# A change to a kernel

A Trainium2 kernel in Tile. Each change is traced through the code before it is run; then its result is given, and at the end why.

## The inputs

From the reference program:

~~~python
D_MODEL = 2048
BATCH = 1
SEQ = 512
DEPTH = 1
ATTN_HEAD_DIM = 64
D_ATTN = D_MODEL // 2
N_ATTN_HEADS = D_ATTN // ATTN_HEAD_DIM
ROT_DIM = ATTN_HEAD_DIM // 4
ROPE_THETA = 500000.0
DILATED_PATTERNS = ((128, 1), (512, 4), (2048, 16))
ATTN_BLOCK = 128
SSM_HEAD_DIM = 64
D_SSM = D_MODEL // 2
N_SSM_HEADS = D_SSM // SSM_HEAD_DIM
SSM_GROUPS = 4
SSM_STATE = 128
CONV_WIDTH = 4
SSD_CHUNK = 128
D_CONV = D_SSM + 2 * SSM_GROUPS * SSM_STATE
DT_MIN = 1e-3
DT_MAX = 1e-1
D_MIX = D_ATTN + D_SSM
D_IN = 3 * D_ATTN + D_SSM + D_CONV + N_SSM_HEADS
N_MEM = 256
N_CROSS_HEADS = 4
CROSS_HEAD_DIM = 128
D_CROSS = N_CROSS_HEADS * CROSS_HEAD_DIM
D_FF = 4 * D_MODEL
EPS = 1e-6
kernel_name = "hymba_ssd_dilated_attn_memxattn_sqrelu"
_drawn_inputs = setup_inputs
def setup_inputs(seed: int = 0) -> dict:
    key = jax.random.key(seed)
    ks = jax.random.split(key, 26)
    f32 = jnp.float32
    def nrm(k, shape, scale):
        return jax.random.normal(k, shape, f32) * scale
    def gain(k, shape):
        return 1.0 + 0.02 * jax.random.normal(k, shape, f32)
    dt0 = jnp.exp(jax.random.uniform(ks[9], (DEPTH, N_SSM_HEADS), f32, math.log(DT_MIN), math.log(DT_MAX)))
    return {
        "x": nrm(ks[0], (BATCH, SEQ, D_MODEL), 1.0),
        "mem": nrm(ks[1], (BATCH, N_MEM, D_MODEL), 1.0),
        "positions": jnp.broadcast_to(jnp.arange(SEQ, dtype=jnp.int32), (BATCH, SEQ)),
        "g_mix": gain(ks[2], (DEPTH, D_MODEL)),
        "w_in": nrm(ks[3], (DEPTH, D_MODEL, D_IN), D_MODEL ** -0.5),
        "g_q": gain(ks[4], (DEPTH, ATTN_HEAD_DIM)),
        "g_k": gain(ks[5], (DEPTH, ATTN_HEAD_DIM)),
        "g_attn_out": gain(ks[6], (DEPTH, D_ATTN)),
        "conv_w": nrm(ks[7], (DEPTH, CONV_WIDTH, D_CONV), CONV_WIDTH ** -0.5),
        "conv_b": nrm(ks[8], (DEPTH, D_CONV), 0.02),
        "dt_bias": dt0 + jnp.log(-jnp.expm1(-dt0)),
        "a_log": jnp.log(jax.random.uniform(ks[10], (DEPTH, N_SSM_HEADS), f32, 1.0, 16.0)),
        "d_skip": 1.0 + 0.1 * jax.random.normal(ks[11], (DEPTH, N_SSM_HEADS), f32),
        "g_ssm_out": gain(ks[12], (DEPTH, D_SSM)),
        "w_out": nrm(ks[13], (DEPTH, D_MIX, D_MODEL), D_MIX ** -0.5),
        "g_cross": gain(ks[14], (DEPTH, D_MODEL)),
        "g_mem": gain(ks[15], (DEPTH, D_MODEL)),
        "w_cq": nrm(ks[16], (DEPTH, D_MODEL, D_CROSS), D_MODEL ** -0.5),
        "w_ckv": nrm(ks[17], (DEPTH, D_MODEL, 2 * D_CROSS), D_MODEL ** -0.5),
        "g_cq": gain(ks[18], (DEPTH, CROSS_HEAD_DIM)),
        "g_ck": gain(ks[19], (DEPTH, CROSS_HEAD_DIM)),
        "w_co": nrm(ks[20], (DEPTH, D_CROSS, D_MODEL), D_CROSS ** -0.5),
        "g_mlp": gain(ks[21], (DEPTH, D_MODEL)),
        "w_up": nrm(ks[22], (DEPTH, D_MODEL, D_FF), D_MODEL ** -0.5),
        "w_down": nrm(ks[23], (DEPTH, D_FF, D_MODEL), D_FF ** -0.5),
    }
def setup_inputs(seed=0):
    import zlib
    import numpy as np
    out = dict(_drawn_inputs(seed))
    spreads = {}
    factors = {'g_q': 5.86,
     'g_k': 5.041,
     'g_attn_out': 5.111,
     'conv_b': 3.896,
     'g_ssm_out': 5.409,
     'g_cross': 8.0,
     'g_mem': 8.0,
     'g_cq': 8.0,
     'g_ck': 8.0,
     'g_mlp': 10.027}
    for name, (base, spread) in spreads.items():
        noise = np.random.default_rng([zlib.crc32(name.encode()), seed]).standard_normal(out[name].shape)
        drawn = base * np.exp(spread * noise) if base else spread * noise
        out[name] = jnp.asarray(drawn.astype(out[name].dtype))
    for name, factor in factors.items():
        out[name] = (out[name] * factor).astype(out[name].dtype)
    return out
~~~

## The kernel

This version passes the check below. Parts that the changes do not touch are left out, as marked.

~~~python
from contextlib import ExitStack
import numpy as np
import concourse.bass as bass
import concourse.tile as tile
from concourse import mybir
from concourse._compat import with_exitstack
F32 = mybir.dt.float32
F32R = mybir.dt.float32r
I32 = mybir.dt.int32
AF = mybir.ActivationFunctionType
OP = mybir.AluOpType
AX = mybir.AxisListType
S = 512
D = 2048
NT = 4
NK = 16
NH = 16
FF = 8192
FCH = 1024
EPS = 1e-6
MAGIC = 12582912.0
TWO_PI = 2.0 * np.pi
C_COL, C_ID, C_TRI, C_FREQ, C_SEL, C_ROW, C_MASK = 0, 192, 320, 448, 456, 472, 640
# ... lines 24 to 26 left out
def pack_vectors(inputs):
# ... lines 28 to 38 left out
    for name in ("g_q", "g_k", "dt_bias", "a_log"):
        n = inputs[name].shape[1]
        c[:, o:o + n] = inputs[name]
        o += n
    c[:, C_ID:C_ID + 128] = np.eye(128, dtype=np.float32)
    for col, dblk in enumerate((3, 2, 1, 0)):
        dist = dblk * 128 + i[:, None] - i[None, :]
        n = (((dist >= 0) & (dist <= 128)).astype(np.float64)
             + ((dist >= 0) & (dist % 4 == 0)) + ((dist >= 0) & (dist % 16 == 0)))
        c[:, C_MASK + col * 128:C_MASK + (col + 1) * 128] = np.where(n > 0, -np.log(np.maximum(n, 1)), 1e30)
    c[:, C_TRI:C_TRI + 128] = i[:, None] <= i[None, :]
    c[:, C_FREQ:C_FREQ + 8] = (500000.0 ** (-2.0 * np.arange(8) / 16.0)).astype(np.float32)
    c[:32, C_SEL:C_SEL + 16] = np.concatenate([np.eye(16), np.eye(16)])
    return c
def pack_rows(w, n):
    k, m = w.shape
    return np.ascontiguousarray(w.reshape(k // 256, 2, 128, m // n, n).transpose(3, 0, 2, 1, 4))
# ... lines 56 to 61 stand in the diff
    return {
        "vec": pack_vectors(inputs),
        "x": np.ascontiguousarray(inputs["x"][0]),
        "xT": np.ascontiguousarray(inputs["x"][0].T),
        "memT": np.ascontiguousarray(inputs["mem"][0].T.reshape(8, 2, 128, 256).transpose(0, 2, 1, 3)),
        "pos": np.ascontiguousarray(inputs["positions"][0].reshape(4, 128).T),
        "wqk": pack_rows(w[:, :2048], 512),
        "wv0": pack_rows(v[:, :320], 320),
        "wv1": pack_rows(v[:, 320:640], 320),
        "wv2": pack_rows(v[:, 640:], 400),
        "wzx": pack_cols(w[:, 3072:6144]),
        "wout": pack_rows(inputs["w_out"][0], 512),
# ... lines 74 to 95 stand in the diff
        return pp.tile([128, 512], F32, name=tag, tag=tag, bufs=MMB if tag == "mm" else 8 - MMB)
    def h3(ap, a):
        return ap.rearrange("p (a b) -> p a b", a=a)
    act.preload_act_table_set("natural_log_exp_and_others")
    cst = cp.tile([128, C_COLS], F32, name="cst")
    nc.sync.dma_start(cst[:, :C_ID], vec[:, :C_ID])
    ident = cst[:, C_ID:C_ID + 128]
    nmask = cst[:, C_MASK:C_MASK + 512]
# ... lines 104 to 109 stand in the diff
    for name, n in COL_VECTORS + (("w0", 16), ("w1", 16), ("w2", 16), ("w3", 16), ("d_skip", 8)):
        cols[name] = cst[:, o:o + n]
        o += n
    c_mix, c_cross, c_mem, c_mlp = (cols[n] for n in ("g_mix", "g_cross", "g_mem", "g_mlp"))
    c_attn, c_ssm, c_ck, c_cb, dsk = (cols[n] for n in ("g_attn_out", "g_ssm_out", "g_ck", "conv_b", "d_skip"))
# ... lines 115 to 117 left out
    def rsqrt(dst, ssq, n):
        w = ssq.shape[1]
        v, y, t = small(w, "v"), small(w, "y"), small(w, "t")
        dve.tensor_scalar(v, ssq, 1.0 / n, EPS, op0=OP.mult, op1=OP.add)
        act.activation(y, v, AF.Ln)
        act.activation(y, y, AF.Exp, scale=-0.5)
        dve.tensor_tensor(t, y, y, OP.mult)
        dve.scalar_tensor_tensor(t, t, -0.5, v, op0=OP.mult, op1=OP.mult)
        dve.scalar_tensor_tensor(dst, t, 1.5, y, op0=OP.add, op1=OP.mult)
# ... lines 127 to 130 left out
        act.activation(y, y, AF.Exp, scale=-0.5)
# ... lines 132 to 135 left out
    def split(src, w=512):
        hi, lo = big(F32R), big(F32R)
        act.activation(hi[:, :w], src, AF.Copy)
        dve.tensor_tensor(lo[:, :w], src, hi[:, :w].bitcast(F32), OP.subtract)
        return hi, lo
    def split_scaled(ps, col, w=512):
        hi, lo = big(F32R), big(F32R)
        act.activation(hi[:, :w], ps, AF.Copy, scale=col)
        dve.scalar_tensor_tensor(lo[:, :w], ps, col, hi[:, :w].bitcast(F32), op0=OP.mult, op1=OP.subtract)
        return hi, lo
    def load(src):
        a, n = src.shape[1], src.shape[2]
        raw = wp.tile([128, 1024], F32, name="wr", tag="wr", bufs=WR)[:, :a * n]
# ... lines 149 to 159 stand in the diff
        pe.matmul(ps, l[0], r[1], start=False, stop=False)
        pe.matmul(ps, l[1], r[0], start=False, stop=stop)
    def gemm_rows(acts, w, nt=NT, ahead=(), hooks=None):
        n, nk = w.shape[3], 2 * w.shape[0]
        ps = [bank("mm") for _ in range(nt)]
# ... lines 165 to 171 stand in the diff
                for t in range(nt):
                    ts = slice(t * 128, t * 128 + 128)
                    mm3(ps[t][:, :n], (acts[k + kk][0][:, ts], acts[k + kk][1][:, ts]),
                        (wh[:, kk, :], wl[:, kk, :]), k + kk == 0, k + kk == nk - 1)
        return ps
    def gemm_cols(acts, w):
        ps = bank("mm")
        nk = len(acts)
        for k in range(0, nk, 8):
            wh, wl = weights(w[k // 8])
            for kk in range(8):
                mm3(ps, (wh[:, kk, :], wl[:, kk, :]), acts[k + kk], k + kk == 0, k + kk == nk - 1)
        return ps
    def transposes(dst, srcs):
        for i, src in enumerate(srcs):
            pe.transpose(dst[:, i * 128:i * 128 + src.shape[0]], src, ident)
    def token_sums(sq, nt):
        p, s = bank(), small(nt, "ts")
        for t in range(nt):
# ... lines 191 to 212 stand in the diff
            act.activation(xt_raw[d], xt_raw[d], AF.Square)
            if d:
                dve.tensor_tensor(xt_raw[0], xt_raw[0], xt_raw[d], OP.add)
        for step in rope_steps[i]:
            step()
        if i == 6:
            act.activation(aneg, aneg, AF.Exp)
# ... lines 220 to 230 stand in the diff
    cqs = cp.tile([128, 1], F32, name="cqs")
    freq = cst[:, C_FREQ:C_FREQ + 8]
    ang, red, jk, sn, cs, zz = (small(32, n) for n in ("ang", "red", "jk", "sn", "cs", "zz"))
    def ts(out_, in_, a, b=None, op0=OP.mult, op1=OP.add):
        if b is None:
            return lambda: dve.tensor_scalar(out_, in_, a, None, op0=op0)
        return lambda: dve.tensor_scalar(out_, in_, a, b, op0=op0, op1=op1)
    def stt(out_, in0, sc, in1, op0=OP.mult, op1=OP.add):
        return lambda: dve.scalar_tensor_tensor(out_, in0, sc, in1, op0=op0, op1=op1)
    def tt(out_, in0, in1, op=OP.mult):
        return lambda: dve.tensor_tensor(out_, in0, in1, op)
    def cpy(out_, in_):
        return lambda: dve.tensor_copy(out_, in_)
    r_ = [ts(cqs, cols["g_cq"], 128.0 ** -0.5), ts(gq_b, gq_b, -(64.0 ** -0.5)), cpy(pos_f, pos_i),
# ... lines 245 to 253 left out
    p1 = 6.28125
    p2 = float(np.round((TWO_PI - p1) * 2.0 ** 21) / 2.0 ** 21)
    p3 = float(TWO_PI - p1 - p2)
    r_ += [stt(ang, jk, -pc, ang) for pc in (p1, p2, p3)]
    r_ += [ts(ang, ang, 0.25), tt(zz, ang, ang), ts(sn, zz, 1.0 / 362880.0)]
    r_ += [stt(sn, sn, cf, zz, OP.add, OP.mult) for cf in (-1.0 / 5040.0, 1.0 / 120.0, -1.0 / 6.0)]
    r_ += [stt(sn, sn, 1.0, ang, OP.add, OP.mult), ts(cs, zz, -1.0 / 3628800.0)]
    r_ += [stt(cs, cs, cf, zz, OP.add, OP.mult) for cf in (1.0 / 40320.0, -1.0 / 720.0, 1.0 / 24.0, -0.5)]
    r_ += [ts(cs, cs, 1.0, op0=OP.add)]
    for _ in range(2):
        r_ += [tt(zz, sn, sn), stt(sn, sn, 2.0, cs, OP.mult, OP.mult), ts(cs, zz, -2.0, 1.0)]
    r_ += [cpy(rope_c[:, :, i, :], h3(cs, 4)) for i in range(2)]
    r_ += [ts(rope_s[:, :, 0, :], h3(sn, 4), -1.0), cpy(rope_s[:, :, 1, :], h3(sn, 4))]
    n_ = -(-len(r_) // 6)
# ... lines 268 to 287 stand in the diff
            dve.tensor_tensor(q3, q3, g_b[:, None, :].to_broadcast([128, 8, 64]), OP.mult)
            q4 = q3[:, :, 0:16].rearrange("p h (a b) -> p h a b", a=2)
            ta, tb = small(128, "ta"), small(128, "tb")
            ta4 = ta.rearrange("p (h a b) -> p h a b", h=8, a=2)
            tb4 = tb.rearrange("p (h a b) -> p h a b", h=8, a=2)
            dve.tensor_tensor(ta4, q4, rope_c[:, t, None, :, :].to_broadcast([128, 8, 2, 8]), OP.mult)
            for i in range(2):
                dve.tensor_tensor(tb4[:, :, i, :], q4[:, :, 1 - i, :],
                                  rope_s[:, t, None, i, :].to_broadcast([128, 8, 8]), OP.mult)
            dve.tensor_tensor(q4, ta4, tb4, OP.add)
        for j in range(4):
            p = bank()
            transposes(p, [qn[t][:, j * 128:j * 128 + 128] for t in range(NT)])
            o = big()
# ... lines 302 to 310 left out
    for h0, nh, w in ((0, 5, wv0), (5, 5, wv1), (10, 6, wv2)):
        ps = gemm_rows(hT, w[0])
# ... lines 313 to 321 left out
    u, s1, z1, p1t = small(64, "u"), small(64, "s1"), small(64, "z1"), small(64, "p1")
    act.activation(u, dtrf, AF.Abs)
    act.activation(u, u, AF.Exp, scale=-1.0)
# ... lines 325 to 329 left out
    for kk in (17, 15, 13, 11, 9, 7, 5, 3):
        dve.scalar_tensor_tensor(p1t, p1t, 1.0 / kk, z1, op0=OP.add, op1=OP.mult)
    dve.scalar_tensor_tensor(p1t, p1t, 1.0, s1, op0=OP.add, op1=OP.mult)
# ... lines 333 to 359 left out
    O = []
    def attention(j):
        PT = {}
        for a in range(2):
            hs = slice(64 * a, 64 * a + 64)
            nmx, den = small(4, "nmx"), small(4, "den")
            P = []
            for t in range(NT):
# ... lines 368 to 374 left out
                act.activation(b[:, :n], b[:, :n], AF.Exp, scale=-1.0, bias=nmx[:, t:t + 1],
                               accum_out=den[:, t:t + 1])
            rd = small(4, "rd")
# ... lines 378 to 403 left out
        act.activation(e, src, AF.Exp, scale=-1.0)
        act.activation(e, e, AF.Ln, bias=onec)
        act.activation(e, e, AF.Exp, scale=-1.0)
        return e
    def conv(ps, ci):
        b, r_ = big(), big()
        dve.tensor_tensor(r_, ps, rb, OP.mult)
        act.activation(b, r_, AF.Identity, bias=c_cb[:, ci:ci + 1], scale=c_cw[3][:, ci:ci + 1])
        for s in range(1, 4):
            dve.scalar_tensor_tensor(b[:, s:], r_[:, :512 - s], c_cw[3 - s][:, ci:ci + 1], b[:, s:],
                                     op0=OP.mult, op1=OP.add)
# ... lines 415 to 417 left out
    BT, CT, BS, CB = {}, {}, {}, {}
    for j in range(8):
        attention(j)
        g = j // 2
        if j % 2 == 0:
# ... lines 423 to 428 stand in the diff
        BS[g] = big()
        act.activation(BS[g][:, :384], p[:, :384], AF.Copy)
        p = bank()
        for c in range(4):
            cs_ = slice(c * 128, c * 128 + 128)
            pe.matmul(p[:, cs_], BT[g][:, cs_], CT[g][:, cs_], start=True, stop=True)
        CB[g] = big()
        dve.tensor_tensor(h3(CB[g], 4), h3(p, 4), tri[:, None, :].to_broadcast([128, 4, 128]), OP.mult)
    def norm_cols(tiles, cols_, n):
        acc = None
        for b in tiles:
            q = big()
            act.activation(q, b, AF.Square)
            if acc is None:
                acc = q
            else:
                dve.tensor_tensor(acc, acc, q, OP.add)
        p = bank()
        pe.matmul(p, ones, acc, start=True, stop=True)
        r = rsqrt_bank(p, n)
# ... lines 449 to 454 stand in the diff
        zt = big()
        dve.tensor_tensor(zt, zp, rb, OP.mult)
        e = silu_gate(zt)
# ... lines 458 to 464 stand in the diff
        dve.tensor_tensor(v4(xdd[:, :384], 3), v4(p[:, :384], 3),
                          ddt[:, 0:3, 2 * j:2 * j + 2, None].to_broadcast([128, 3, 2, 64]), OP.mult)
        st = bank()
# ... lines 468 to 474 stand in the diff
                o = c * 128 + a * 64
                dve.scalar_tensor_tensor(H[:, o:o + 64], H[:, o - 128:o - 64], cdec[:, c, 2 * j + a:2 * j + a + 1],
                                         st[:, o:o + 64], op0=OP.mult, op1=OP.add)
        Wt, Ce = [], []
        for a in range(2):
# ... lines 480 to 489 stand in the diff
                    act.activation(w[:, cs_], bc[:, cs_], AF.Relu, bias=acs[:, c, h:h + 1], scale=-1.0)
                else:
                    dve.tensor_scalar(w[:, cs_], bc[:, cs_], acs[:, c, h:h + 1], 0.0, op0=OP.subtract, op1=OP.min)
            act.activation(w, w, AF.Exp, scale=-1.0 if a == 0 else 1.0)
            dve.tensor_tensor(w, w, CB[g], OP.mult)
            Wt.append(w)
            Ce.append(ce)
        y = bank()
        for c in range(4):
            cs_ = slice(c * 128, c * 128 + 128)
            for a in range(2):
                o = c * 128 + a * 64
                pe.matmul(y[64 * a:64 * a + 64, cs_], xd[:, o:o + 64], Wt[a][:, cs_], start=True, stop=c == 0)
            for a in range(2):
                o = c * 128 + a * 64
                if c:
                    pe.matmul(y[64 * a:64 * a + 64, cs_], H[:, o - 128:o - 64], Ce[a][:, cs_], start=False, stop=True)
        dve.scalar_tensor_tensor(xt, xt, dsk[:, j:j + 1], y, op0=OP.mult, op1=OP.add)
        dve.tensor_tensor(xt, xt, zt, OP.mult)
        return xt
    Y = []
    prev = None
    for j in range(9):
        if j < 8:
            xt = conv(gemm_cols(hT, wzx[8 + j]), j)
            zp = gemm_cols(hT, wzx[j])
        if prev:
            Y.append(ssd(j - 1, *prev))
            if j % 2 == 0:
# ... lines 519 to 632 stand in the diff
            transposes(p, [P[h, t][:, m * 128:m * 128 + 128] for t in range(NT)])
            b = big()
            if m:
                act.activation(b, p, AF.Copy)
# ... lines 637 to 679 stand in the diff
    import concourse.bacc as _bacc
    from concourse.bass_utils import run_bass_kernel_spmd as _run
    nc = _bacc.Bacc("TRN2", target_bir_lowering=False, num_devices=1)
    arrays, args = {}, []
    packed = pack({k: np.asarray(v) for k, v in inputs.items()})
    for name in _ARRAYS:
        a = packed[name]
        arrays[f"in_{name}_dram"] = a
        args.append(nc.dram_tensor(f"in_{name}_dram", a.shape, mybir.dt.from_np(a.dtype), kind="ExternalInput").ap())
    args.append(nc.dram_tensor("out_0_dram", (1, S, D), F32, kind="ExternalOutput").ap())
# ... lines 690 to 693 left out
~~~

## The check

Each version is built for the chip and then run in the instruction-level simulator with its race detector on. The run must end, and the outputs must be finite and agree with the reference within bounds. A version can fail by a data race, a semaphore race, a deadlock, NaN or inf, wrong values, a read of memory that it has not written, or a refusal by the build. The simulator fills memory that was never written with NaN and refuses most reads of bytes that still belong to an earlier tile. Tile gives a tile its slot at its first write; tiles of one tag take their slots in the order in which the code first writes them, while other ready work may be reordered; a deadlock over slots is found when the kernel is built.

## Change 1, to the kernel above

~~~diff
--- before.py
+++ after.py
@@ -56,6 +56,10 @@
 def pack_cols(w):
     k, m = w.shape
     return np.ascontiguousarray(w.reshape(k // 1024, 8, 128, m // 128, 128).transpose(3, 0, 2, 1, 4))
+def pack_up(w):
+    k, m = w.shape
+    t = w.reshape(k // 512, 2, 2, 128, m // 256, 2, 128).transpose(4, 0, 3, 5, 2, 1, 6)
+    return np.ascontiguousarray(np.stack([t[:, :, :, 1, 0], t[:, :, :, 0, 0], t[:, :, :, 0, 1], t[:, :, :, 1, 1]], axis=3))
 def pack(inputs):
     w = inputs["w_in"][0]
     v = np.concatenate([w[:, 2048:3072], w[:, 6144:6160]], axis=1)
@@ -74,22 +78,27 @@
         "wcq": pack_rows(inputs["w_cq"][0], 512),
         "wckv": pack_rows(inputs["w_ckv"][0], 512),
         "wco": pack_rows(inputs["w_co"][0], 512),
-        "wup": pack_cols(inputs["w_up"][0]),
+        "wup": pack_up(inputs["w_up"][0]),
         "wdown": pack_rows(inputs["w_down"][0], 512),
     }
 @with_exitstack
 def tile_layer(ctx, tc, vec, x, xT, memT_d, pos, wqk, wv0, wv1, wv2, wzx, wout, wcq, wckv, wco, wup, wdown,
-               out):
+               out, dump=None):
     nc = tc.nc
     act, dve, pe = nc.scalar, nc.vector, nc.tensor
     out = out[0]
     cp = ctx.enter_context(tc.tile_pool(name="cp", bufs=1))
     wp = ctx.enter_context(tc.tile_pool(name="wp", bufs=2))
-    bp = ctx.enter_context(tc.tile_pool(name="bp", bufs=NBUF))
+    dp = ctx.enter_context(tc.tile_pool(name="dp", bufs=1, space=bass.MemoryType.DRAM))
     sp = ctx.enter_context(tc.tile_pool(name="sp", bufs=4))
     pp = ctx.enter_context(tc.tile_pool(name="pp", bufs=8, space=bass.MemoryType.PSUM))
+    bp = ctx.enter_context(tc.tile_pool(name="bp", bufs=NBUF))
+    mixer = ExitStack()
+    bq = mixer.enter_context(tc.tile_pool(name="bq", bufs=NBUFQ))
     def big(dtype=F32):
         return bp.tile([128, 512], dtype, name="b", tag="b")
+    def scratch():
+        return bq.tile([128, 512], F32, name="q", tag="q")
     def small(w, name="s"):
         return sp.tile([128, w], F32, name=name, tag=f"s{w}", bufs=4 if w > 32 else 12)
     def bank(tag="aux"):
@@ -104,6 +113,8 @@
     tri = cst[:, C_TRI:C_TRI + 128]
     ones = cp.tile([128, 128], F32, name="ones")
     nc.gpsimd.memset(ones, 1.0)
+    for _ in range(WARM):
+        pe.matmul(bank()[:, :128], ones, ones, start=True, stop=True)
     onec = cp.tile([128, 1], F32, name="onec")
     nc.gpsimd.memset(onec, 1.0)
     cols, o = {}, C_COL
@@ -149,11 +160,12 @@
         nc.sync.dma_start(h3(raw, a), src)
         return raw, a, a * n
     def weights(src):
-        raw, a, n = src if isinstance(src, tuple) else load(src)
-        hi = wp.tile([128, 1024], F32R, name="wh", tag="wh", bufs=WH)[:, :n]
-        lo = wp.tile([128, 1024], F32R, name="wl", tag="wl", bufs=WH)[:, :n]
-        act.activation(hi, raw, AF.Copy)
-        dve.tensor_tensor(lo, raw, hi.bitcast(F32), OP.subtract)
+        with tc.high_priority(PRI):
+            raw, a, n = src if isinstance(src, tuple) else load(src)
+            hi = wp.tile([128, 1024], F32R, name="wh", tag="wh", bufs=WH)[:, :n]
+            lo = wp.tile([128, 1024], F32R, name="wl", tag="wl", bufs=WH)[:, :n]
+            act.activation(hi, raw, AF.Copy)
+            dve.tensor_tensor(lo, raw, hi.bitcast(F32), OP.subtract)
         return h3(hi, a), h3(lo, a)
     def mm3(ps, l, r, start, stop):
         pe.matmul(ps, l[0], r[0], start=start, stop=False)
@@ -165,7 +177,8 @@
         for k in range(0, nk, 2):
             if hooks:
                 hooks[0](k // 2)
-            wh, wl = weights(ahead[k // 2] if k // 2 < len(ahead) else w[k // 2])
+            ahd = ahead[k // 2] if k // 2 < len(ahead) else w[k // 2]
+            wh, wl = ahd if isinstance(ahd, tuple) and len(ahd) == 2 else weights(ahd)
             if hooks:
                 hooks[1](k // 2)
             for kk in range(2):
@@ -191,22 +204,35 @@
             pe.matmul(p[:, t:t + 1], sq[:, t * 128:t * 128 + 128], onec, start=True, stop=True)
         dve.tensor_copy(s, p[:, :nt])
         return s
-    xt_raw, ahead = [], []
+    xt_raw, ahead, ahead_1 = [], [], []
+    pos_i = cp.tile([128, 4], I32, name="pos_i")
+    first = wp.tile([128, 1024], F32, name="wr", tag="wr", bufs=WR)
+    ahead.append((first, 2, 1024))
     for d in range(NK):
         xt_raw.append(big())
         nc.sync.dma_start(xt_raw[d], xT[d * 128:d * 128 + 128, :])
-        if d % 4 == 1 and d < 12:
-            ahead.append(load(wqk[0, d // 4]))
+        if d < 2:
+            nc.sync.dma_start(first[:, d * 512:d * 512 + 512], wqk[0, 0, :, d])
+        elif d in (3, 5, 10, 13):
+            ahead.append(load(wqk[0, len(ahead)]))
         if d == 3:
+            nc.sync.dma_start(pos_i, pos)
             nc.sync.dma_start(cst[:, C_ID:], vec[:, C_ID:])
-    pos_i = cp.tile([128, 4], I32, name="pos_i")
-    nc.sync.dma_start(pos_i, pos)
     hT = []
     rx = cp.tile([128, 4], F32, name="rx")
+    rx2 = cp.tile([128, 4], F32, name="rx2")
     rb = cp.tile([128, 512], F32, name="rb")
     def split_h(i):
+        if i == 0:
+            hi = wp.tile([128, 1024], F32R, name="wh", tag="wh", bufs=WH)
+            lo = wp.tile([128, 1024], F32R, name="wl", tag="wl", bufs=WH)
+            ahead[0] = h3(hi, 2), h3(lo, 2)
         for d in range(2 * i, 2 * i + 2):
             hT.append(split_scaled(xt_raw[d], c_mix[:, d:d + 1]))
+            if i == 0:
+                w = slice(d * 512, d * 512 + 512)
+                act.activation(hi[:, w], first[:, w], AF.Copy)
+                dve.tensor_tensor(lo[:, w], first[:, w], hi[:, w].bitcast(F32), OP.subtract)
     sel = cp.tile([32, 16], F32R, name="sel")
     def first_chunk(i):
         for d in range(2 * i, 2 * i + 2):
@@ -220,11 +246,14 @@
             dve.tensor_scalar(aneg, aneg, -1.0, None, op0=OP.mult)
             dve.tensor_copy(sel, cst[0:32, C_SEL:C_SEL + 16])
         if i == 7:
-            rsqrt(rx, token_sums(xt_raw[0], NT), D)
-            p = bank()
-            for t in range(NT):
-                pe.transpose(p[:, t * 128:t * 128 + 128], rx[:, t:t + 1].to_broadcast([128, 128]), ident)
-            dve.tensor_copy(rb, p)
+            ahead_1.append(weights(wqk[1, 0]))
+    def token_norm():
+        rsqrt(rx, token_sums(xt_raw[0], NT), D)
+        dve.tensor_tensor(rx2, rx, rx, OP.mult)
+        p = bank()
+        for t in range(NT):
+            pe.transpose(p[:, t * 128:t * 128 + 128], rx[:, t:t + 1].to_broadcast([128, 128]), ident)
+        dve.tensor_copy(rb, p)
     pos_f = cp.tile([128, 4], F32, name="pos_f")
     rope_c = cp.tile([128, 4, 2, 8], F32, name="rope_c")
     rope_s = cp.tile([128, 4, 2, 8], F32, name="rope_s")
@@ -268,20 +297,24 @@
     rope_steps = [[], *(r_[i * n_:(i + 1) * n_] for i in range(6)), []]
     def qk_chunk(i, g_b, dst):
         if i:
-            ps = gemm_rows(hT, wqk[i])
+            ps = gemm_rows(hT, wqk[i], ahead=ahead_1 if i == 1 else ())
         else:
             with tc.manual_schedule():
                 ps = gemm_rows(hT, wqk[0], ahead=ahead, hooks=(split_h, first_chunk))
+            token_norm()
         sq = small(32, "sqh")
         qn = []
         for t in range(NT):
             q, b = big(), big()
             qn.append(q)
-            act.activation(q, ps[t], AF.Copy, scale=rx[:, t:t + 1])
+            act.activation(q, ps[t], AF.Copy)
             act.activation(b, q, AF.Square)
             dve.tensor_reduce(sq[:, t * 8:t * 8 + 8], h3(b, 8), AX.X, OP.add)
         rs = small(32, "rs")
+        rxb = rx[:, :, None].to_broadcast([128, 4, 8])
+        dve.tensor_tensor(h3(sq, 4), h3(sq, 4), rx2[:, :, None].to_broadcast([128, 4, 8]), OP.mult)
         rsqrt(rs, sq, 64)
+        dve.tensor_tensor(h3(rs, 4), h3(rs, 4), rxb, OP.mult)
         for t in range(NT):
             q3 = h3(qn[t], 8)
             dve.tensor_tensor(q3, q3, rs[:, t * 8:t * 8 + 8, None].to_broadcast([128, 8, 64]), OP.mult)
@@ -423,6 +456,7 @@
             BT[g] = conv(gemm_cols(hT, wzx[16 + g]), 8 + g)
         else:
             CT[g] = conv(gemm_cols(hT, wzx[20 + g]), 12 + g)
+    if dump: dump("O", O)
     for g in range(4):
         p = bank()
         transposes(p, [BT[g][:, c * 128:c * 128 + 128] for c in range(3)])
@@ -449,6 +483,7 @@
         for i, b in enumerate(tiles):
             dve.scalar_tensor_tensor(b, b, cols_[:, i:i + 1], r, op0=OP.mult, op1=OP.mult)
     norm_cols(O, c_attn, 1024)
+    if dump: dump("On", O)
     cat = [split(b) for b in O]
     def ssd(j, xt, zp):
         g = j // 2
@@ -458,7 +493,7 @@
         dve.tensor_tensor(zt, zt, e, OP.mult)
         p = bank()
         transposes(p, [xt[:, c * 128:c * 128 + 128] for c in range(4)])
-        xd, xdd = big(), big()
+        xd, xdd = scratch(), scratch()
         def v4(ap, n=4):
             return ap.rearrange("p (c h d) -> p c h d", c=n, h=2)
         dve.tensor_tensor(v4(xd), v4(p), dt[:, :, 2 * j:2 * j + 2, None].to_broadcast([128, 4, 2, 64]), OP.mult)
@@ -468,7 +503,7 @@
         for c in range(3):
             cs_ = slice(c * 128, c * 128 + 128)
             pe.matmul(st[:, cs_], BS[g][:, cs_], xdd[:, cs_], start=True, stop=True)
-        H = big()
+        H = scratch()
         act.activation(H[:, :128], st[:, :128], AF.Copy)
         for c in range(1, 3):
             for a in range(2):
@@ -480,10 +515,10 @@
             h = 2 * j + a
             bc = bank()
             pe.matmul(bc, sel[:, h:h + 1].to_broadcast([32, 128]), acsT, start=True, stop=True)
-            ce = big()
+            ce = scratch()
             act.activation(ce[:, 128:], bc[:, 128:], AF.Exp)
             dve.tensor_tensor(ce[:, 128:], ce[:, 128:], CT[g][:, 128:], OP.mult)
-            w = big()
+            w = scratch()
             for c in range(4):
                 cs_ = slice(c * 128, c * 128 + 128)
                 if a == 0:
@@ -519,114 +554,139 @@
                 g = (j - 1) // 2
                 norm_cols(Y[2 * g:2 * g + 2], c_ssm[:, 2 * g:2 * g + 2], 256)
         prev = (xt, zp)
+    if dump: dump("Yn", Y)
+    mixer.close()
+    wq = ctx.enter_context(tc.tile_pool(name="wq", bufs=WQ, reuse_waits="tile"))
     xres = {}
     ss2 = cp.tile([128, 16], F32, name="ss2")
     ss3 = cp.tile([128, 16], F32, name="ss3")
-    def residual_T(n, ss_, cols_, dst):
-        for t in range(NT):
-            q = big()
-            act.activation(q, xres[t, n], AF.Square, accum_out=ss_[:, 4 * t + n:4 * t + n + 1])
-        for i in range(4):
-            d = 4 * n + i
-            p = bank()
-            transposes(p, [xres[t, n][:, i * 128:i * 128 + 128] for t in range(NT)])
-            dst.append(split_scaled(p, cols_[:, d:d + 1]))
+    x2d = dp.tile([4, 4, 128, 512], F32, name="x2d")
+    x3d = dp.tile([4, 4, 128, 512], F32, name="x3d")
+    def residual(b, ps, t, n, ss_, dst):
+        q = big()
+        dve.tensor_tensor(b, b, ps, OP.add)
+        act.activation(q, b, AF.Square, accum_out=ss_[:, 4 * t + n:4 * t + n + 1])
+        act.dma_start(dst[t, n], b)
     cat += [split(b) for b in Y]
     x2T = []
     for n in range(4):
+        xr = []
         for t in range(NT):
-            xres[t, n] = big()
-            nc.sync.dma_start(xres[t, n], x[t * 128:t * 128 + 128, n * 512:n * 512 + 512])
+            xr.append(big())
+            nc.sync.dma_start(xr[t], x[t * 128:t * 128 + 128, n * 512:n * 512 + 512])
         ps = gemm_rows(cat, wout[n])
         for t in range(NT):
-            dve.tensor_tensor(xres[t, n], xres[t, n], ps[t], OP.add)
-        residual_T(n, ss2, c_cross, x2T)
+            residual(xr[t], ps[t], t, n, ss2, x2d)
+        for i in range(4):
+            p = bank()
+            transposes(p, [xr[t][:, i * 128:i * 128 + 128] for t in range(NT)])
+            x2T.append(split_scaled(p, c_cross[:, 4 * n + i:4 * n + i + 1]))
+        if dump: dump("x2_%d" % n, xr)
     def row_rstd(ss_):
-        s4, r = small(4, "s4"), cp.tile([128, 4], F32, name="rr", tag="rr", bufs=2)
+        s4, r, v = small(4, "s4"), cp.tile([128, 4], F32, name="rr", tag="rr", bufs=2), cp.tile([128, 4], F32, name="rv", tag="rv", bufs=2)
         dve.tensor_reduce(s4, h3(ss_, 4), AX.X, OP.add)
         rsqrt(r, s4, D)
-        return r
-    r2 = row_rstd(ss2)
-    ps = gemm_rows(x2T, wcq[0])
-    memT, msq = [], None
-    for d in range(0, NK, 2):
+        dve.tensor_scalar(v, s4, 1.0 / D, EPS, op0=OP.mult, op1=OP.add)
+        return r, v
+    def split_to(hi, lo, src):
+        act.activation(hi, src, AF.Copy)
+        dve.tensor_tensor(lo, src, hi.bitcast(F32), OP.subtract)
+    H0, H1 = slice(0, 256), slice(256, 512)
+    order = [wcq[0, 0]]
+    for k in range(8):
+        order += [wcq[0, k + 1] if k < 7 else wckv[0, 0], wco[k // 2, k % 2]]
+    order += [wckv[0, k] for k in range(1, 8)] + [wckv[1, k] for k in range(8)]
+    raws, wts, cow = [], [], []
+    def fetch():
+        if len(raws) < len(order):
+            raws.append(load(order[len(raws)]))
+    def take():
+        p = len(wts) + len(cow) // 2
+        if p == len(order):
+            return
+        if p % 2 or p > 16 or p == 0:
+            wts.append(weights(raws[p]))
+        else:
+            cow.extend(split(raws[p][0][:, i * 512:i * 512 + 512]) for i in range(2))
+        fetch()
+    def mms(ps, acts, i, k, nk):
+        wh, wl = wts[i]
+        for kk in range(2):
+            for t in range(len(ps)):
+                ts = slice(t * 128, t * 128 + 128)
+                mm3(ps[t], (acts[2 * k + kk][0][:, ts], acts[2 * k + kk][1][:, ts]), (wh[:, kk, :], wl[:, kk, :]),
+                    k + kk == 0, 2 * k + kk == 2 * nk - 1)
+    for _ in range(3):
+        fetch()
+    take()
+    r2, v2 = row_rstd(ss2)
+    memT, msq = [], []
+    def mem_unit(k):
         b = big()
-        nc.gpsimd.dma_start(h3(b, 2), memT_d[d // 2])
-        for i in range(2):
-            memT.append(split_scaled(b[:, 256 * i:256 * i + 256], c_mem[:, d + i:d + i + 1], 256))
+        nc.gpsimd.dma_start(h3(b, 2), memT_d[k])
+        mh, ml = big(F32R), big(F32R)
+        for i, m in enumerate((H0, H1)):
+            g = c_mem[:, 2 * k + i:2 * k + i + 1]
+            act.activation(mh[:, m], b[:, m], AF.Copy, scale=g)
+            dve.scalar_tensor_tensor(ml[:, m], b[:, m], g, mh[:, m].bitcast(F32), op0=OP.mult, op1=OP.subtract)
+            memT.append((mh[:, m], ml[:, m]))
         act.activation(b, b, AF.Square)
-        if msq is None:
-            msq = b
+        if k:
+            dve.tensor_tensor(msq[0], msq[0], b, OP.add)
         else:
-            dve.tensor_tensor(msq, msq, b, OP.add)
-    dve.tensor_tensor(msq[:, :256], msq[:, :256], msq[:, 256:], OP.add)
+            msq.append(b)
     rm = cp.tile([128, 2], F32, name="rm")
-    rsqrt(rm, token_sums(msq, 2), D)
-    def head_norm(src, nt):
-        sq = small(4 * nt, "hq")
-        for t in range(nt):
+    def mem_rstd():
+        rsqrt(rm, token_sums(msq[0], 2), D)
+    def rows_out(ps, r):
+        o = []
+        for t in range(len(ps)):
+            o.append(big())
+            act.activation(o[t], ps[t], AF.Copy, scale=r[:, t:t + 1])
+        return o
+    def head_sums(src):
+        sq = small(4 * len(src), "hq")
+        for t in range(len(src)):
             q = big()
             act.activation(q, src[t], AF.Square)
             dve.tensor_reduce(sq[:, 4 * t:4 * t + 4], h3(q, 4), AX.X, OP.add)
-        r = small(4 * nt, "hr")
+        return sq
+    def head_rstd(sq):
+        r = small(sq.shape[1], "hr")
         rsqrt(r, sq, 128)
-        for t in range(nt):
+        return r
+    def head_scale(src, r, ts_):
+        for t in ts_:
             dve.tensor_tensor(h3(src[t], 4), h3(src[t], 4),
                               r[:, 4 * t:4 * t + 4, None].to_broadcast([128, 4, 128]), OP.mult)
-    qc = []
-    for t in range(NT):
+    def head_T(src, h, col):
+        p = bank()
+        transposes(p, [b[:, h * 128:h * 128 + 128] for b in src])
+        o, n = big(), len(src) * 128
+        act.activation(o[:, :n], p[:, :n], AF.Copy, scale=col)
+        return o
+    P, qcT, kcT = {}, [], []
+    def scores(h, tp):
+        s = bank()
+        for i in range(2):
+            t = 2 * tp + i
+            pe.matmul(s[:, 256 * i:256 * i + 256], qcT[h][:, t * 128:t * 128 + 128], kcT[h][:, :256],
+                      start=True, stop=True)
+        nm, den = small(2, "nm"), small(2, "dn")
+        dve.tensor_reduce(nm, h3(s, 2), AX.X, OP.max, negate=True)
         b = big()
-        act.activation(b, ps[t], AF.Copy, scale=r2[:, t:t + 1])
-        qc.append(b)
-    head_norm(qc, NT)
-    qcT = []
-    for h in range(4):
-        p = bank()
-        transposes(p, [qc[t][:, h * 128:h * 128 + 128] for t in range(NT)])
-        b = big()
-        act.activation(b, p, AF.Copy, scale=cqs)
-        qcT.append(b)
-    psk = gemm_rows(memT, wckv[0], 2)
-    kc = []
-    for m in range(2):
-        b = big()
-        act.activation(b, psk[m], AF.Copy, scale=rm[:, m:m + 1])
-        kc.append(b)
-    head_norm(kc, 2)
-    kcT = []
-    for h in range(4):
-        p = bank()
-        transposes(p, [kc[m][:, h * 128:h * 128 + 128] for m in range(2)])
-        b = big()
-        act.activation(b[:, :256], p[:, :256], AF.Copy, scale=c_ck)
-        kcT.append(b)
-    P = {}
-    for h in range(4):
-        for tp in range(2):
-            s = bank()
-            for i in range(2):
-                t = 2 * tp + i
-                pe.matmul(s[:, 256 * i:256 * i + 256], qcT[h][:, t * 128:t * 128 + 128], kcT[h][:, :256],
-                          start=True, stop=True)
-            nm, den, rd = small(2, "nm"), small(2, "dn"), small(2, "rdc")
-            dve.tensor_reduce(nm, h3(s, 2), AX.X, OP.max, negate=True)
-            b = big()
-            for i in range(2):
-                act.activation(b[:, 256 * i:256 * i + 256], s[:, 256 * i:256 * i + 256], AF.Exp,
-                               bias=nm[:, i:i + 1], accum_out=den[:, i:i + 1])
-            dve.reciprocal(rd, den)
-            for i in range(2):
-                dve.tensor_scalar(b[:, 256 * i:256 * i + 256], b[:, 256 * i:256 * i + 256], rd[:, i:i + 1], None,
-                                  op0=OP.mult)
-                P[h, 2 * tp + i] = b[:, 256 * i:256 * i + 256]
-    psv = gemm_rows(memT, wckv[1], 2)
-    vc = []
-    for m in range(2):
-        b = big()
-        act.activation(b, psv[m], AF.Copy, scale=rm[:, m:m + 1])
-        vc.append(b)
-    OcT = []
-    for h in range(4):
+        for i in range(2):
+            act.activation(b[:, 256 * i:256 * i + 256], s[:, 256 * i:256 * i + 256], AF.Exp,
+                           bias=nm[:, i:i + 1], accum_out=den[:, i:i + 1])
+            P[h, 2 * tp + i] = b[:, 256 * i:256 * i + 256]
+        return h, tp, den
+    def normalize(h, tp, den):
+        rd = small(2, "rdc")
+        dve.reciprocal(rd, den)
+        for i in range(2):
+            p = P[h, 2 * tp + i]
+            dve.tensor_scalar(p, p, rd[:, i:i + 1], None, op0=OP.mult)
+    def probs_T(h):
         pt = []
         for m in range(2):
             p = bank()
@@ -637,43 +697,239 @@
             else:
                 dve.tensor_copy(b, p)
             pt.append(b)
-        p = bank()
+        return pt
+    def weighted(h, pt, vc):
+        p = bank("mm")
         for m in range(2):
             pe.matmul(p, vc[m][:, h * 128:h * 128 + 128], pt[m], start=m == 0, stop=m == 1)
-        OcT.append(split(p))
-    x3T = []
-    for n in range(4):
-        ps = gemm_rows(OcT, wco[n])
+        return split(p)
+    XF = []
+    def forms_T(n, xr):
+        for j in range(4):
+            p = bank("aux" if n % 2 else "mm")
+            transposes(p, [xr[t][:, j * 128:j * 128 + 128] for t in range(NT)])
+            xc = big()
+            act.activation(xc, p, AF.Copy, scale=c_mlp[:, 4 * n + j:4 * n + j + 1])
+            yield xc
+    def forms(xa, xb, hl, half):
+        f1, f2 = big(), big()
+        dve.tensor_tensor(f1[:, H0], xa[:, H1], xa[:, H0], OP.subtract)
+        dve.tensor_tensor(f1[:, H1], xb[:, H1], f1[:, H0], OP.subtract)
+        dve.tensor_tensor(f2[:, H0], xb[:, H1], xa[:, H1], OP.subtract)
+        dve.tensor_tensor(f2[:, H1], xb[:, H0], f1[:, H1], OP.subtract)
+        out_ = [tuple(a[:, half] for a in hl)]
+        split_to(*out_[0], xa[:, H0])
+        for src in (xb, f1, f2):
+            hl_ = split(src)
+            out_ += [tuple(a[:, H] for a in hl_) for H in (H0, H1)]
+        XF.append(out_)
+    def load_rows(n):
+        xr = []
         for t in range(NT):
-            dve.tensor_tensor(xres[t, n], xres[t, n], ps[t], OP.add)
-        residual_T(n, ss3, c_mlp, x3T)
-    r3 = row_rstd(ss3)
-    r3q = cp.tile([128, 4], F32, name="r3q")
-    dve.tensor_tensor(r3q, r3, r3, OP.mult)
-    def up(f):
-        res = []
+            xr.append(big())
+            nc.gpsimd.dma_start(xr[t], x2d[t, n])
+        return xr
+    def third_out(n, xr, ps):
+        xs = []
+        for t in range(NT):
+            dve.tensor_tensor(xr[t], xr[t], ps[t], OP.add)
+            xs.append(big())
+            act.activation(xs[t], xr[t], AF.Copy, scale=r2[:, t:t + 1])
+            act.dma_start(x3d[t, n], xr[t])
+        if dump: dump("x3_%d" % n, xr)
+        return xs
+    def third_sums(n, xr):
+        q = big()
+        for t in range(NT):
+            act.activation(q, xr[t], AF.Square, accum_out=ss3[:, 4 * t + n:4 * t + n + 1])
+    prods = ((0, 0, 0, H0), (1, 1, 0, H1), (2, 6, 1, H0), (3, 3, 1, H1), (4, 4, 2, H0), (5, 5, 2, H1), (6, 2, 3, H0))
+    adr = [dp.tile([128, 512], F32, name=f"a{f}") for f in range(FF // 128)]
+    def up_weights(f, q):
+        raw = wp.tile([128, 1024], F32, name="wr", tag="wr", bufs=WR)
+        nc.sync.dma_start(raw, wup[f, q].rearrange("p a b c -> p (a b c)"))
+        return f, q, raw
+    def up_forms(w):
+        f, q, raw = w
+        w21, w11, w12, w22 = (raw[:, 256 * i:256 * i + 256] for i in range(4))
+        hi = wp.tile([128, 1024], F32R, name="wh", tag="wh", bufs=WH)
+        sw = wq.tile([128, 1024], F32, name="sw", tag="sw")
+        shi = wq.tile([128, 1024], F32R, name="sh", tag="sh")
+        act.activation(hi[:, :768], raw[:, 256:], AF.Copy)
+        s1, s2, s3, s4 = (sw[:, 256 * i:256 * i + 256] for i in range(4))
+        dve.tensor_tensor(s1, w21, w22, OP.add)
+        dve.tensor_tensor(s2, s1, w11, OP.subtract)
+        dve.tensor_tensor(s3, w11, w21, OP.subtract)
+        dve.tensor_tensor(s4, w12, s2, OP.subtract)
+        act.activation(shi, sw, AF.Copy)
+        lo = wp.tile([128, 1024], F32R, name="wl", tag="wl", bufs=WH)
+        slo = wq.tile([128, 1024], F32R, name="sl", tag="sl")
+        dve.tensor_tensor(lo[:, :768], raw[:, 256:], hi[:, :768].bitcast(F32), OP.subtract)
+        dve.tensor_tensor(slo, sw, shi.bitcast(F32), OP.subtract)
+        wf = [tuple(h3(a[:, 256 * i:256 * i + 256], 2) for a in (hi, lo)) for i in range(3)]
+        return wf + [tuple(h3(a[:, 256 * i:256 * i + 256], 2) for a in (shi, slo)) for i in range(4)]
+    def up_bank(f):
+        return [bank("aux" if f % 2 else "mm") for _ in range(4)]
+    def up_products(ps, q, d, wf):
+        for wi, xi, b, H in prods:
+            w, xf = wf[wi], XF[2 * q + d][xi]
+            st, sp_ = q == 0 and d == 0 and H is H0, q == 3 and d == 1
+            pe.matmul(ps[b][:, H], w[0][:, d], xf[0], start=st, stop=False, skip_group_check=True)
+            pe.matmul(ps[b][:, H], w[0][:, d], xf[1], start=False, stop=False, skip_group_check=True)
+            pe.matmul(ps[b][:, H], w[1][:, d], xf[0], start=False, stop=sp_, skip_group_check=True)
+    def up_out(f, ps):
+        p1, p2, p4, p5, p6, p7, p3 = (ps[b][:, H] for _, _, b, H in prods)
+        s, u, oa, ob = big(), big(), big(), big()
+        act.activation(s[:, H0], p1, AF.Copy)
+        dve.tensor_tensor(oa[:, H0], p2, s[:, H0], OP.add)
+        dve.tensor_tensor(u[:, H0], p6, s[:, H0], OP.add)
+        dve.tensor_tensor(u[:, H1], p7, u[:, H0], OP.add)
+        dve.tensor_tensor(s[:, H1], p5, u[:, H0], OP.add)
+        dve.tensor_tensor(ob[:, H1], p5, u[:, H1], OP.add)
+        dve.tensor_tensor(ob[:, H0], p4, u[:, H1], OP.add)
+        dve.tensor_tensor(oa[:, H1], p3, s[:, H1], OP.add)
+        for i, o in enumerate((oa, ob)):
+            act.activation(o, o, AF.Relu)
+            act.activation(o, o, AF.Square)
+            act.dma_start(adr[2 * f + i], o)
+    c2 = cp.tile([128, 4], F32, name="c2")
+    uw, uf = [], []
+    with tc.manual_schedule():
+        ps = [bank("mm") for _ in range(NT)]
+        for k in range(8):
+            take()
+            mem_unit(k)
+            take()
+            mms(ps, x2T, k, k, 8)
+        psk = [bank() for _ in range(2)]
+        for k in range(8):
+            take()
+            if k == 0:
+                dve.tensor_tensor(msq[0][:, H0], msq[0][:, H0], msq[0][:, H1], OP.add)
+                qc = rows_out(ps, r2)
+            if k == 1:
+                sq = head_sums(qc)
+            if k == 2:
+                rq = head_rstd(sq)
+            if k in (3, 4):
+                head_scale(qc, rq, (2 * k - 6, 2 * k - 5))
+            if k == 5:
+                mem_rstd()
+            if k > 5:
+                qcT += [head_T(qc, h, cqs) for h in (2 * k - 12, 2 * k - 11)]
+            mms(psk, memT, 8 + k, k, 8)
+        pend = []
+        psv = [bank("mm") for _ in range(2)]
+        for k in range(8):
+            take()
+            if k == 0:
+                kc = rows_out(psk, rm)
+                sq = head_sums(kc)
+            if k == 1:
+                head_scale(kc, head_rstd(sq), range(2))
+                xr = [load_rows(0)]
+            if k == 3:
+                kcT += [head_T(kc, h, c_ck) for h in range(4)]
+            if k >= 4:
+                for tp in range(2):
+                    e = scores(k - 4, tp)
+                    if pend:
+                        normalize(*pend.pop())
+                    pend.append(e)
+            mms(psv, memT, 16 + k, k, 8)
+        normalize(*pend.pop())
+        vc = rows_out(psv, rm)
+        pt = [probs_T(0), probs_T(1)]
+        OcT = []
+        for h in range(4):
+            OcT.append(weighted(h, pt[h], vc))
+            if h < 2:
+                pt.append(probs_T(h + 2))
+        xr.append(load_rows(1))
+        uw += [up_weights(0, 0), up_weights(0, 1), up_weights(0, 2)]
+        def co(n, ps, k):
+            for t in range(NT):
+                mm3(ps[t], tuple(a[:, t * 128:t * 128 + 128] for a in OcT[k]), cow[4 * n + k], k == 0, k == 3)
+        for n in range(4):
+            ps = [bank("aux" if n % 2 else "mm") for _ in range(NT)]
+            co(n, ps, 0)
+            if n == 0:
+                uf += [up_forms(w) for w in uw[:2]]
+            elif n == 1:
+                uf.append(up_forms(uw[2]))
+            if n in (1, 3):
+                co(n, ps, 1)
+            if n:
+                xc = list(forms_T(n - 1, xs))
+                hl = big(F32R), big(F32R)
+                forms(xc[0], xc[1], hl, H0)
+                third_sums(n - 1, xr[n - 1])
+            if n in (1, 2):
+                xr.append(load_rows(n + 1))
+            if n in (0, 2):
+                co(n, ps, 1)
+            co(n, ps, 2)
+            if n > 1:
+                forms(xc[2], xc[3], hl, H1)
+            co(n, ps, 3)
+            xs = third_out(n, xr[n], ps)
+            if n == 1:
+                forms(xc[2], xc[3], hl, H1)
+        uw.append(up_weights(0, 3))
+        pu = up_bank(0)
+        for d in range(2):
+            up_products(pu, 0, d, uf[0])
+        xc = list(forms_T(3, xs))
+        hl = big(F32R), big(F32R)
+        forms(xc[0], xc[1], hl, H0)
+        third_sums(3, xr[3])
+        for d in range(2):
+            up_products(pu, 1, d, uf[1])
+        uf.append(up_forms(uw[3]))
+        forms(xc[2], xc[3], hl, H1)
+        for q in (2, 3):
+            for d in range(2):
+                up_products(pu, q, d, uf[q])
+    up_out(0, pu)
+    r3, _ = row_rstd(ss3)
+    dve.tensor_tensor(c2, r3, r3, OP.mult)
+    dve.tensor_tensor(c2, c2, v2, OP.mult)
+    for f in range(1, FF // 256):
+        ps = up_bank(f)
+        for q in range(4):
+            wf = up_forms(up_weights(f, q))
+            for d in range(2):
+                up_products(ps, q, d, wf)
+        up_out(f, ps)
+    acc = {}
+    for f in range(FF // FCH):
+        aT = []
         for i in range(FCH // 128):
-            ps = gemm_cols(x3T, wup[f * FCH // 128 + i])
-            b = big()
-            act.activation(b, ps, AF.Relu)
-            dve.scalar_tensor_tensor(b, ps, 0.0, b, op0=OP.max, op1=OP.mult)
-            res.append(split(b))
-        return res
-    def down(f, aT):
+            H = slice(i % 2 * 512, i % 2 * 512 + 512)
+            if f or i >= 4:
+                b, hi, lo = big(), big(F32R), big(F32R)
+            else:
+                if i % 2 == 0:
+                    wide = [wq.tile([128, 1024], dt_, name=n, tag=n) for n, dt_ in (("sw", F32), ("sh", F32R), ("sl", F32R))]
+                b, hi, lo = (w[:, H] for w in wide)
+            nc.sync.dma_start(b, adr[f * FCH // 128 + i])
+            split_to(hi, lo, b)
+            aT.append((hi, lo))
         for n in range(4):
+            if f == 0:
+                for t in range(NT):
+                    acc[t, n] = big()
+                    nc.sync.dma_start(acc[t, n], x3d[t, n])
             ps = gemm_rows(aT, wdown[n, f * FCH // 256:(f + 1) * FCH // 256])
             for t in range(NT):
-                dve.scalar_tensor_tensor(xres[t, n], ps[t], r3q[:, t:t + 1], xres[t, n], op0=OP.mult, op1=OP.add)
+                dve.scalar_tensor_tensor(acc[t, n], ps[t], c2[:, t:t + 1], acc[t, n], op0=OP.mult, op1=OP.add)
                 if f == FF // FCH - 1:
-                    nc.sync.dma_start(out[t * 128:t * 128 + 128, n * 512:n * 512 + 512], xres[t, n])
-    cur = up(0)
-    for f in range(FF // FCH):
-        nxt = up(f + 1) if f + 1 < FF // FCH else None
-        down(f, cur)
-        cur = nxt
-NBUF = 80
-WR, WH = 3, 2
+                    nc.sync.dma_start(out[t * 128:t * 128 + 128, n * 512:n * 512 + 512], acc[t, n])
+NBUF = 66
+NBUFQ = 12
+WR, WH, WQ = 2, 3, 2
 MMB = 4
+WARM = 12
+PRI = 100
 _ARRAYS = ("vec", "x", "xT", "memT", "pos", "wqk", "wv0", "wv1", "wv2", "wzx", "wout", "wcq", "wckv", "wco",
            "wup", "wdown")
 def kernel(**inputs):
~~~

### Trace

1. Hunks in order.
- `pack_up` packs `wup` as (32, 4, 128, 4, 2, 128).
- Pools: `dp` (DRAM) and `bq` (12 slots) are added. `bp` goes from 80 to 66 slots.
- Twelve warm-up matmuls write `aux` banks.
- `weights` is wrapped in `tc.high_priority`.
- `ahead` may now hold finished hi/lo pairs.
- The `xT` and `wqk` prologue loads are reordered.
- `token_norm` leaves the hook, and `rx` is folded into `rs`.
- `ssd` scratch moves to tag `q`.
- `mixer.close()` is followed by `wq`, with tags `sw`, `sh`, `sl`.
- The residual goes through `x2d` and `x3d`.
- Cross attention runs under `tc.manual_schedule()`.
- The up projection becomes seven products, and `adr` holds the activations.
- Constants: `WR, WH, WQ = 2, 3, 2`.

2. Prologue. Do five `wr` tiles with `WR = 2` block the SP queue? Loads are issued at d=0/1 (`first`), 3, 5, 10 and 13. The d=5 load needs `first` released, which `split_h(0)` does after reading `xt_raw[0]` and `xt_raw[1]`, both queued earlier. The d=10 load needs `ahead[1]` consumed, which needs `xt_raw[2]` and `xt_raw[3]`. The d=13 load needs `ahead[2]`, hence `xt_raw[4]` and `xt_raw[5]`. `pos_i` is queued at d=3. Every wait points backwards. `hooks[0]` replaces `ahead[0]` before `ahd` reads it, and `len(ahd) == 2` separates a pair from a raw 3-tuple.

3. Norm folding. Is the per-head norm still right? `sq` comes from unscaled `q`. It is multiplied by `rx2` = rx², and after `rsqrt`, `rs` is multiplied by `rx`. That equals normalizing rx·q. Shapes are [128,4,8] throughout.

4. `bq` and `bp` in the mixer. One `ssd` takes seven `q` tiles: `xd`, `xdd`, `H`, two `ce` and two `w`. Twelve slots suffice, since each tile's readers never wait on the next `ssd`. In `bp` at j=2 the visible tiles are 32 `hT`, 16 `cat`, 12 of BS/CB/CT and about five others, or 65 of 66. The attention part's totals depend on lines left out, so no verdict rests on them. `wq` is 3 tags × 2 × 4 KiB = 24 KiB, the size of `bq`.

5. Strassen-Winograd algebra. `raw` holds w21, w11, w12, w22, and `wf` is w11, w12, w22, s1 to s4. `f2[:, H1]` is xb[H0] minus T2, which is the negated T4, and `up_out` adds p4, so the signs agree. p1+p2, U4+p3, U3+p4 and U3+p5 are the four blocks. Each DVE op in `up_out` has one PSUM input.

6. Accumulation bits. Two groups share a bank, and only the first H0 matmul has start. The Trainium skill's PSUM page allows this for disjoint columns: the H1 group finds its bits clear and overwrites. In `prods`, H0 precedes H1 in banks 0, 1 and 2, so this holds.

7. Scaling. `xs` is x3·r2, so squared activations need (r3/r2)². `c2` is r3² times `v2` = 1/r2². Correct.

8. Weight stream. `order` has 32 entries: index 0, odd ones and those past 16 go to `wts` (24), and even 2 to 16 go to `cow`. Before loop k's `mms(ps, x2T, k, k, 8)` the takes reach p=2k+2, so `wts[k]` exists. The third initial `fetch` waits on the first raw, and `take()` frees it. `wh` needs two slots of three here.

9. Banks in the `wco` loop. n=0 uses `mm`, n=1 `aux`, n=2 `mm` and n=3 `aux`. `forms_T(n - 1)` uses the other tag, already drained by `third_out(n - 1)`. No cycle through PSUM.

10. Do the prefetched up weights fit their slots? At n=0, `uf += [up_forms(w) for w in uw[:2]]` first-writes two tiles each of `sw`, `sh` and `sl`. At n=1, `uf.append(up_forms(uw[2]))` asks for a third. `wh` and `wl` have three slots, so they fit. `sw` of `uw[0]` is read only by `act.activation(shi, sw, AF.Copy)` and `dve.tensor_tensor(slo, sw, ...)`, so it frees. `sh` and `sl` have `WQ = 2` slots, both held by `uf[0]` and `uf[1]`.

11. Who frees the first `sh`? The last reader of `uf[0]`'s last four forms is `up_products(pu, 0, d, uf[0])`, after the n loop. It reads `XF[0]` and `XF[1]`. Those come from `forms(xc[0], xc[1], hl, H0)` and the later `forms(xc[2], xc[3], hl, H1)` at n=1, whose `xc` is written by `act.activation(xc, p, AF.Copy, ...)` in `forms_T(0, xs)`.

12. Order on ACT. At n=1 the third `act.activation(shi, sw, AF.Copy)` is written before `xc = list(forms_T(n - 1, xs))`. All of this is inside `with tc.manual_schedule():`, taken here as keeping the written order per engine. In that order the `xc` copies sit behind a write waiting for `sh`. Cycle: third `shi` waits for `up_products(pu, 0, ...)`, which waits for `XF[0]`, which waits for `xc`, which is behind `shi`. Independently, PE must also finish the `co` matmuls for n=1 to 3 first; `third_out`'s ACT copies for n=1 to 3 queue behind the same instruction.

13. Could something loosen it? `reuse_waits="tile"` on `wq` reads as a rule about taking over the closed pool's space, not as additional slots. DVE's `slo` has the same shortage. If the manual block permitted ACT to reorder, `forms_T` could go ahead; the Trainium skill does not say how the block behaves.

14. Remaining places. The `wide` tiles in the down phase take two generations of each `wq` tag after the up loop; no hold remains. `adr` and `x3d` are DRAM tiles written before they are read in code order. `acc` adds 16 `bp` tiles after `XF` dies.

15. Weighing. Arithmetic, banks and the weight stream close. The one fault is the third `sh`/`sl` tile against two slots, met on the written order when the kernel is built. The forecast is a slot deadlock, with doubt only over how strictly the manual block fixes ACT's order.

Verdict before the run: it deadlocks (chance of passing: 14 in 100).

### Result

The version deadlocked.

~~~text
DeadlockException: Deadlock detected!
Tile sh_8197 (needed by I-8203, InstActivation from kernel.py::763) is waiting for a slot of tag 'sh' (without tag= or offset=, a tile's tag is its name) of pool 'wq' (bufs=2); all of that tag's slots are held by sh_8103, sh_8116.
Tile wr_8995 (needed by I-8996, InstDMACopy from kernel.py::749) is waiting for a slot of tag 'wr' (without tag= or offset=, a tile's tag is its name) of pool 'wp' (bufs=2); all of that tag's slots are held by wr_8637, wr_8938.
Tile mm_8343 (needed by I-8347, InstMatmult from kernel.py::171) is waiting for a slot of tag 'mm' (without tag= or offset=, a tile's tag is its name) of pool 'pp' (bufs=4); all of that tag's slots are held by mm_8220, mm_8227, mm_8234, mm_8241.
If the tiles on a line above must be live at the same time, raise bufs= for their tag or give some of them another tag.
  line 946, in kernel: with tile.TileContext(nc) as tc:
~~~

## Trying a fix

Steps 10 to 12 found this. `sh_8197` is `uf[2]`'s; `sh_8103` and `sh_8116` belong to `uf[0]` and `uf[1]`. `mm_8343` and `wr_8995` wait downstream. The third `up_forms` must follow `up_products(pu, 0, d, uf[0])`; raising `WQ` to 3 would cost 12 KiB more per partition.

~~~diff
--- before.py
+++ after.py
@@ -855,6 +855,4 @@
             if n == 0:
                 uf += [up_forms(w) for w in uw[:2]]
-            elif n == 1:
-                uf.append(up_forms(uw[2]))
             if n in (1, 3):
                 co(n, ps, 1)
@@ -879,4 +877,5 @@
         for d in range(2):
             up_products(pu, 0, d, uf[0])
+        uf.append(up_forms(uw[2]))
         xc = list(forms_T(3, xs))
         hl = big(F32R), big(F32R)
~~~

The third `sh` and `sl` now wait only on products that need `XF[0]` and `XF[1]`, both written earlier. `uf[3]` likewise follows the q=1 products. `raw` of `uw[2]` stays longer, but `uw[3]` takes the slot of `uw[1]`. `bp` reaches about 63 of 66 by count. A race over the reused `wq` space, or a numerical fault behind the deadlock, remains possible; passing is likelier. Chance of passing: 77 in 100.

The patched version passed the check.

The patched version passes, so the deadlock is cured under the check; it was not run on a chip. The one call moved carries `sh` and `sl` alike, and the pass shows that `bp` and `wr` suffice, not that 63 is the exact count. It gives up preparing `uf[2]` during the `wco` loop; the prefetch of `uw[2]` stays. "must follow" is too strict: while `WQ = 2`, the call must follow what those products wait for on ACT and DVE, and by that rule it could also stand just before them; this was not run. Nor does `mm_8343` only wait downstream: on PE the matmul that needs it stands ahead of the products that free `sh_8103`. The printed code shows no other place to mend.

## Why change 1 failed

A tag's next tile needs a slot whose remaining readers can all run without that tile and, in a manually ordered block, without anything queued behind its write; the message and the written order of the code fit this rule. Before the change, `up` took its weights through `gemm_cols`, which asked for each `wh` and `wl` just ahead of the products that read them. In the written order, no up weights were converted before the code that builds those products' inputs.

On a chip. The build stops while the instructions are being ordered, so no program exists and nothing reaches a chip.

The trace in hindsight. The forecast was right; steps 10 to 12 decided it.

Step 9, "No cycle through PSUM", holds for the banks taken alone, but the stop also runs through `mm`: the four held tiles are likely the undrained `forms_T(0, xs)` banks. The patched version keeps those banks and passes.

Step 10, `sw` "is read only by" the `shi` and `slo` lines, is false: `dve.tensor_tensor(s2, s1, w11, OP.subtract)` and the `s4` line also read it. The release still holds.

Steps 12 and 13 left open how `manual_schedule` and `reuse_waits` behave. The result agrees with the readings taken there: two slots were counted, and no reordering let the `xc` copies pass.

To carry over. When tiles are prefetched, count the live tiles of each tag against its slots. Where there is one too many, check that the readers of some tile that holds a slot do not need the tile that waits. In a manually ordered block, check also that they need, directly or through another engine's queue, nothing written after the waiting write on its engine.
